# A change to a kernel

A Trainium2 kernel in raw Bass. Each change is traced through the code before it is run; then its result is given, and at the end why.

## The inputs

From the reference program:

~~~python
D_MODEL = 1024
BATCH = 1
SEQ = 256
DEPTH = 2
N_HEADS = 16
HEAD_DIM = D_MODEL // N_HEADS
D_FF = 4 * D_MODEL
N_A_LAYERS = DEPTH // 2
N_B_LAYERS = DEPTH - N_A_LAYERS
MOBA_BLOCK = 256
MOBA_TOPK = 3
MOBA_Q_CHUNK = 16
FOX_Q_BLOCK = 128
RMS_EPS = 1e-6
NEG_INF = -1e30
DEPTH_2 = 1
EXPAND = 2
D_MIX = EXPAND * D_MODEL
D_SSD = D_MIX // 2
D_MLA = D_MIX - D_SSD
SSD_HEAD_DIM = 64
SSD_HEADS = D_SSD // SSD_HEAD_DIM
SSD_GROUPS = 2
SSD_HPG = SSD_HEADS // SSD_GROUPS
SSD_STATE = 128
CONV_WIDTH = 4
CHUNK = 128
MLA_HEADS = 8
QK_NOPE = 64
QK_ROPE = 32
QK_DIM = QK_NOPE + QK_ROPE
V_HEAD = D_MLA // MLA_HEADS
Q_LORA = 384
KV_LORA = 256
ROPE_THETA = 10000.0
Q_BLOCK = 128
D_FF_2 = 2816
N_MOD = 9
EPS = 1e-6
D_CONV = D_SSD + 2 * SSD_GROUPS * SSD_STATE
IN_WIDTHS = (D_SSD, D_SSD, SSD_GROUPS * SSD_STATE, SSD_GROUPS * SSD_STATE,
             SSD_HEADS, Q_LORA, KV_LORA, QK_ROPE)
D_IN_PROJ = sum(IN_WIDTHS)
IN_SPLITS = tuple(int(v) for v in np.cumsum(IN_WIDTHS)[:-1])
def setup_inputs(seed=0):
    out = dict(first_inputs(seed))
    for name, value in second_inputs(seed + 1).items():
        if name != "x":
            out[name + "_2"] = value
    return out
def setup_inputs(seed=0):
    import zlib
    import numpy as np
    out = dict(_drawn_inputs(seed))
    spreads = {}
    factors = {'attn_norm': 8.0,
     'kv_norm': 8.0,
     'mlp_norm': 3.275,
     'final_norm': 2.708,
     'conv_b_2': 7.442,
     'd_skip_2': 7.442,
     'ssd_norm_w_2': 3.302,
     'q_norm_w_2': 8.0,
     'kv_norm_w_2': 3.142,
     'mla_norm_w_2': 3.257,
     'norm_ffn2_2': 3.438}
    for name, (base, spread) in spreads.items():
        noise = np.random.default_rng([zlib.crc32(name.encode()), seed]).standard_normal(out[name].shape)
        drawn = base * np.exp(spread * noise) if base else spread * noise
        out[name] = __import__('jax').numpy.asarray(drawn.astype(out[name].dtype))
    for name, factor in factors.items():
        out[name] = (out[name] * factor).astype(out[name].dtype)
    return out
~~~

## The kernel

This version passes the check below. Parts that the changes do not touch are left out, as marked.

~~~python
import itertools
from contextlib import ExitStack
import numpy as np
import concourse.bass as bass
from concourse import mybir
ALU = mybir.AluOpType
ACT = mybir.ActivationFunctionType
AX_X = mybir.AxisListType.X
F32 = mybir.dt.float32
F32R = mybir.dt.float32r
I32 = mybir.dt.int32
U32 = mybir.dt.uint32
P = 128
S = 256
TT = S // P
D = 1024
CT = D // P
H = 16
DH = D // H
F1 = 4096
F2 = 2816
HM = 8
# ... lines 23 to 31 left out
SEG = S + P
# ... lines 33 to 51 left out
U_TAIL = U_FFN1 + N_FFN
# ... lines 53 to 55 left out
U_Z = U_TAIL + 14
# ... lines 57 to 63 left out
FFN_BODY = 2
# ... lines 65 to 76 left out
O_PARTS = [(0, 4), (4, 7), (7, 8)]
# ... lines 78 to 88 left out
COL_A = {n: sum(k for _, k in ROWS_A[:i]) for i, (n, _) in enumerate(ROWS_A)}
# ... lines 90 to 96 left out
def build(nc, t_in, out):
    g = t_in
    with ExitStack() as ctx:
        def sb(name, shape, dt=F32):
            return ctx.enter_context(nc.sbuf_tensor(name, shape, dt))
        def sem(name):
            return ctx.enter_context(nc.semaphore(name))
# ... lines 104 to 107 left out
        xn = sb("xn", [P, TT, D])
# ... lines 109 to 119 left out
        cum = sb("cum", [P, S])
# ... lines 121 to 129 left out
        sums = sb("sums", [P, 8])
        newt = sb("newt", [P, 5, 4])
# ... lines 132 to 137 left out
        sm = sb("sm", [P, 8, TT * H])
        rowc = sb("rowc", [P, SEG], F32R)
        rowf = sb("rowf", [P, SEG])
# ... lines 141 to 147 left out
        ps = ctx.enter_context(nc.psum_tensor("ps", [P, 8, 512], F32))
# ... lines 149 to 178 left out
        cb = st[:, 8192:8192 + 2 * SEG].rearrange("p (g n) -> p g n", g=2)
        sq_scratch = st[:, 9216:10240].rearrange("p (t n) -> p t n", t=TT)
        bc = nB[:].rearrange("p (c n) -> p c n", c=4)
# ... lines 182 to 199 left out
        w_used = sem("w_used")
# ... lines 201 to 234 left out
        dstep = sem("dstep")
# ... lines 236 to 245 left out
        r_ready = sem("r_ready")
# ... lines 247 to 250 left out
        exped = sem("exped")
# ... lines 252 to 287 left out
        gate_done = sem("gate_done")
# ... lines 289 to 295 left out
        row_f = sem("row_f")
        crow_hi = sem("crow_hi")
# ... lines 298 to 310 left out
        mla_done = sem("mla_done")
# ... lines 312 to 316 left out
        z_raw = sem("z_raw")
        z_half = sem("z_half")
        krope_done = sem("krope_done")
        mla_act = sem("mla_act")
# ... lines 321 to 326 left out
        conv_out = sem("conv_out")
        xs_T = sem("xs_T")
        xs_tok = sem("xs_tok")
# ... lines 330 to 335 stand in the diff
        tiles_done = sem("tiles_done")
        dec_exp = sem("dec_exp")
        dec_m = sem("dec_m")
        y_done = sem("y_done")
        y_added = sem("y_added")
# ... lines 341 to 366 left out
        def bank(b, n=512):
            return ps[:, b, 0:n]
# ... lines 369 to 380 left out
        def up_end(n0, i, j, per, body):
            first = n0 + (1 if per == 2 else 2)
            later = n0 + per * j + (0 if per == 2 else 1)
            return first if isinstance(i, int) and i == 0 and j == 0 else i * (per * body) + later
        def outer_blocks(o):
            return o.rearrange("p (k n) -> p k n", k=3)[:, 0:3:2]
# ... lines 387 to 513 left out
        def _(pool):
            G = nc.gpsimd
            n = [0]
            def link(ins):
                n[0] += 1
                ins.then_inc(pstep, 1)
                pool.wait_ge(pstep, n[0])
# ... lines 521 to 535 left out
            G.tensor_copy(maskv[:, P:S], work[:, P:2 * P]).then_inc(const, 1)
# ... lines 537 to 543 left out
            for h in range(H):
# ... lines 545 to 547 left out
                G.tensor_scalar(bias[h], base, slope * DH ** 0.5, None, ALU.mult).then_inc(bias_done, 1)
# ... lines 549 to 553 left out
            G.tensor_tensor(place[:, 96:128], place[:, 96:128], ident[:, 96:128], ALU.add).then_inc(place_done, 1)
# ... lines 555 to 570 left out
            link(G.memset(pairs_, 0.0))
            for q in range(2):
                link(G.affine_select(out=pairs_[:, q:P:2], in_=pairs_[:, q:P:2], compare_op=ALU.not_equal, fill=1.0,
                                     base=DH, pattern=[[1, DH]], channel_multiplier=-1))
            link(G.memset(below[:], 0.0))
            link(G.affine_select(out=outer_blocks(below[:]), in_=outer_blocks(below[:]), compare_op=ALU.is_ge,
                                 fill=NEG, base=2 * DH, pattern=[[0, 2], [1, P]], channel_multiplier=-2))
            G.tensor_copy(rowc[DH:P], below[DH:P]).then_inc(tiles_done, 1)
            pool.wait_ge(tiles_done, 1)
            pool.wait_ge(sel_done, 1)
            for h in range(H):
# ... lines 582 to 590 stand in the diff
            done = [0]
            def split(n, s, size=UNIT):
                act.wait_ge(w_landed[s], landed(n, s))
                if not isinstance(n, int) or n >= RING:
                    act.wait_ge(w_used, used(n))
                A.activation(whi[:, s, 0:size], raw[:, s, 0:size], ACT.Copy).then_inc(w_hi, 1)
# ... lines 597 to 610 left out
            def spare_split(size=UNIT):
# ... lines 612 to 614 left out
                A.activation(bhf[:, 0:size], raw[:, s, 0:size], ACT.Copy).then_inc(w_hi, 1)
                done[0] += 1
            def split_half(v, first_done):
# ... lines 618 to 623 left out
                A.activation(whi[:, s, cols], raw[:, s, cols], ACT.Copy).then_inc(w_hi if v else first_done, 1)
                done[0] += v
            def square(j):
                for t in range(TT):
# ... lines 628 to 631 left out
                    A.activation(xn[:, t], x[:, t], ACT.Square, accum_out=sums[:, t:t + 1]).then_inc(sq_done, 1)
# ... lines 633 to 650 left out
            def scale_rows(idx):
                act.wait_ge(r_ready, idx + 1)
                A.activation(xn[:, 1], x[:, 1], ACT.Copy, scale=newt[:, 2, 1:2]).then_inc(xn1_done, 1)
            def gate_copy(k, factor):
                act.wait_ge(gate_ps, k + 1)
                A.activation(gB[:], banks(0, D), ACT.Copy, scale=factor).then_inc(gate_done, 1)
# ... lines 657 to 665 left out
            def root(b, t):
                act.wait_ge(m_part, 2 * b + t + 1)
                A.activation(newt[:, 1, t:t + 1], newt[:, 0, t:t + 1], ACT.Sqrt).then_inc(root_part, 1)
            def root_table():
                A.activation(newt[:, 4, 3:4], ident[:, 0:1], ACT.Sqrt)
            def half_gained(gain, shift):
                act.wait_ge(half_tr, 1)
                for c in range(2):
                    ins = A.activation(tmp2[:, 0, c * S:c * S + P], ps[:, TBANK[0], c * S:c * S + P], ACT.Identity,
                                       scale=gain(c), bias=shift(c))
                ins.then_inc(half_hi, 1)
            def part_square(b, t, v):
                cols = slice(512 * v, 512 * v + 512)
                act.wait_ge(x_part, 4 * b + 2 * t + v + 1)
                return A.activation(fscr[:, 2 * t + v] if b == 0 else xn[:, t, cols], x[:, t, cols], ACT.Square,
                                    scale=D ** -0.5, accum_out=sums[:, 2 * t + v:2 * t + v + 1])
            def entry(stage_name, gain, shift):
# ... lines 683 to 691 left out
                def half_gained(t):
                    for c0, c1 in HALF_GROUPS[t][1 - t:]:
# ... lines 694 to 697 left out
                        for c in range(c0, c1):
                            ins = A.activation(tmp2[:, c // 4, (c % 4) * P:(c % 4 + 1) * P],
                                               ps[:, HALF_BANK[t][c // 4], (c % 4) * P:(c % 4 + 1) * P], ACT.Identity,
                                               scale=gain(c), bias=shift(c))
# ... lines 702 to 713 left out
                A.activation(xn[:, 1, 512:D], (xn if b == 0 else x)[:, 1, 512:D], ACT.Copy,
                             scale=newt[:, 2, 1:2]).then_inc(xn_act, 1)
# ... lines 716 to 723 left out
            def first_h(k, t):
                act.wait_ge(h_half_T, 2 * k + t + 1)
                A.activation(hh[:, 0, :, t * P:(t + 1) * P], by_c(ps[:, 2 + t, 0:S]),
                             ACT.Copy).then_inc(h_hi if t else h_half_hi, 1)
            def part_norm(b, ahead=None):
                root_table()
                for t in range(TT):
# ... lines 731 to 740 left out
                    A.activation(xn[:, t, cols], x[:, t, cols], ACT.Copy,
                                 scale=newt[:, 2, t:t + 1]).then_inc(xn_act, 1)
            def plain(h0, j, dst):
                act.wait_ge(pv_done, h0 + 4 * (j + 1))
                A.activation(dst, by_c(bank(4 + j % 2)), ACT.Copy).then_inc(in_hi, 1)
            def head_exp(hg, h, src, scale):
# ... lines 747 to 750 left out
                A.activation(pb[:, b, 0:P], src(b)[:, 0:P], ACT.Exp, bias=nmx[:, b, 0:1], scale=scale,
                             accum_out=rs[:, 0, h:h + 1])
                A.activation(pb[:, b, P:SEG], src(b)[:, P:SEG], ACT.Exp, bias=nmx[:, b, 1:2], scale=scale,
                             accum_out=rs[:, 1, h:h + 1]).then_inc(exped, 1)
            def p_copy(hg, h):
# ... lines 756 to 758 left out
                A.activation(pt[:, h % 2], bank(2 + h % 2, SEG), ACT.Copy).then_inc(p_copied, 1)
            def w_copy(hg, h):
# ... lines 761 to 763 left out
                A.activation(pt4[:, h % 4], bank(2 + h % 2, SEG), ACT.Copy).then_inc(p_copied, 1)
            def mla_heads(h0, scale):
                for h in range(HM):
# ... lines 767 to 772 stand in the diff
                if u >= 2:
                    act.wait_ge(conv_out, u - 1)
                for q in range(2):
                    c = 2 * u + q
                    ins = A.activation(conv_buf(u)[:, q], ps[:, X_BANK[u], q * S:(q + 1) * S], ACT.Identity,
                                       scale=conv_w(3, c), bias=vA[:, COL_A["conv_b_2"] + c:COL_A["conv_b_2"] + c + 1])
                ins.then_inc(conv0, 1)
            def conv_silu(u):
                act.wait_ge(conv_acc, u + 1)
                dst = xsT[:, 2 * u:2 * u + 2] if u < 4 else bc[:, 2 * (u - 4):2 * (u - 4) + 2]
                A.activation(dst, conv_buf(u), ACT.Silu).then_inc(conv_out, 1)
            def kv_copy(half):
                act.wait_ge(w_used, U_KV[half] + 1)
                src = banks(0, 768).rearrange("p (h n) -> p h n", h=4)
                A.activation(ktok[:, 0].rearrange("p (h n) -> p h n", h=HM)[:, 4 * half:4 * half + 4, 0:NOPE],
                             src[:, :, 0:NOPE], ACT.Copy)
                A.activation(vm[:, 0].rearrange("p (h n) -> p h n", h=HM)[:, 4 * half:4 * half + 4],
                             src[:, :, NOPE:192], ACT.Copy).then_inc(mq_tok, 1)
            def block_heads(n0, h0, att):
                def p_exp(h):
                    head_exp(h0 + h, h, lambda b: bank(b, SEG), DH ** -0.5)
# ... lines 794 to 818 left out
            def tok_copy(idx, b0, dst):
                act.wait_ge(w_used, TOK_END[idx])
                act.wait_ge(r_ready, idx + 1)
                A.activation(dst, banks(b0, dst.shape[1]), ACT.Copy, scale=newt[:, 2, 0:1]).then_inc(tok_copied, 1)
            def chunk(cs, used_units, b, silu, buf, between=None):
# ... lines 824 to 828 left out
                if silu:
                    A.activation(hr, bank(b), ACT.Silu).then_inc(gated, 1)
# ... lines 831 to 833 left out
                    A.activation(hh[:, buf].rearrange("p c n -> p (c n)"), hs, ACT.Copy).then_inc(h_hi, 1)
                else:
                    A.activation(hr, bank(b), ACT.Relu).then_inc(gated, 1)
                    act.wait_ge(gated, cs1)
                    A.activation(hh[:, buf].rearrange("p c n -> p (c n)"), hr, ACT.Square).then_inc(h_hi, 1)
            def gated_chunk(cs, k, gate_used, buf, between=None):
                act.wait_ge(w_used, gate_used)
                A.activation(by_c(g_low), both(6, 1), ACT.Copy).then_inc(g_copied, 1)
# ... lines 842 to 846 left out
                A.activation(by_c(u_low), both(4, 1), ACT.Copy).then_inc(u_copied, 1)
                act.wait_ge(h_sq, cs + 1)
                A.activation(hh[:, buf].rearrange("p c n -> p (c n)"), hs, ACT.Copy).then_inc(h_hi, 1)
            def plain_chunk(cs, k, used_units, buf):
                act.wait_ge(w_used, used_units)
                A.activation(by_c(p_low), both(5, 1), ACT.Copy).then_inc(p_copied_low, 1)
# ... lines 853 to 860 left out
                A.activation(hh[:, buf].rearrange("p c n -> p (c n)"), hs, ACT.Copy).then_inc(h_hi, 1)
# ... lines 862 to 885 left out
            def swiglu(n0, c0):
# ... lines 887 to 907 left out
                last = (CH2 - 1) // FFN_BODY - 1
# ... lines 909 to 931 left out
            A.activation(whi[:, 0, 0:1024], raw[:, 0, 0:1024], ACT.Copy).then_inc(first_hi, 1)
            gained("attn0", ah, col(vA, COL_A, "attn_norm"), first=2)
            act.wait_ge(w_landed[0], 16)
            A.activation(whi[:, 0, 1024:UNIT], raw[:, 0, 1024:UNIT], ACT.Copy).then_inc(w_hi, 1)
# ... lines 936 to 951 left out
            A.activation(wfh[:], wf[:], ACT.Copy).then_inc(wf_hi, 1)
# ... lines 953 to 965 left out
            A.activation(sm[:, 2], sm[:, 1], ACT.Exp).then_inc(sp_exp, 1)
            act.wait_ge(sp_one, 1)
            A.activation(sm[:, 4], sm[:, 3], ACT.Ln).then_inc(sp_ln, 1)
            splits(U_ATT1 + U_V + 3)
            act.wait_ge(row_f, 1)
# ... lines 971 to 991 left out
            A.activation(tail[:, 0], banks(0, TAILW), ACT.Copy).then_inc(tail_act, 1)
# ... lines 993 to 1001 left out
            A.activation(sm[:, 2], sm[:, 1], ACT.Exp).then_inc(sp_exp, 1)
# ... lines 1003 to 1006 left out
            A.activation(sm[:, 4], sm[:, 3], ACT.Ln).then_inc(sp_ln, 1)
# ... lines 1008 to 1017 left out
            A.activation(qtok[:, 0], banks(0, 768), ACT.Copy).then_inc(mq_tok, 1)
# ... lines 1019 to 1028 left out
            splits(U_Z + 1)
            conv_silu(4)
            conv_tap0(5)
            splits(U_Z + 2)
            act.wait_ge(xs_T, 1)
            act.wait_ge(krope_done, 1)
            A.activation(xs[:, 0], banks(0, D), ACT.Copy).then_inc(xs_tok, 1)
            conv_silu(5)
            splits(U_Z + 3)
            act.wait_ge(w_used, U_Z + 2)
            A.activation(z[:, :, 0:512], ps[:, 6:8], ACT.Silu).then_inc(z_done, 1)
            act.wait_ge(mqk_T, 2)
            for b in range(4):
                ins = A.activation(qTm[0:QK, 2 * b:2 * b + 2], ps[0:QK, b].rearrange("p (h n) -> p h n", h=2), ACT.Copy)
            ins.then_inc(mqk_copied, 1)
            splits(U_OUT)
            mla_heads(2 * H, QK ** -0.5)
            for k, (lo, hi) in enumerate(O_PARTS):
                if k:
                    act.wait_ge(mla_sq, k)
                for t in range(TT):
                    act.wait_ge(o_ready, 2 * k + t + 1)
# ... lines 1051 to 1064 stand in the diff
                ins = A.activation(bh[:, c], ps[:, MLA_BANK[c // 2], (c % 2) * S:(c % 2 + 1) * S], ACT.Copy,
                                   scale=vA[:, w:w + 1])
                if c % 2:
                    ins.then_inc(in_hi, 1)
            act.wait_ge(ac_done, 1)
            for h in range(H):
                act.wait_ge(row_ps, h + 1)
                if h >= 2:
                    act.wait_ge(dec_m, h - 1)
# ... lines 1074 to 1079 stand in the diff
            act.wait_ge(z_raw, 2)
            A.activation(z[:, :, 512:D], z[:, :, 512:D], ACT.Silu).then_inc(z_done, 1)
            for t in range(TT):
                act.wait_ge(y_ready, t + 1)
                for gr in range(2):
                    ins = A.activation(xn[:, t, 512 * gr:512 * gr + 512], xs[:, t, 512 * gr:512 * gr + 512],
                                       ACT.Square, accum_out=sums[:, 2 * t + gr:2 * t + gr + 1])
# ... lines 1087 to 1093 left out
            gate_copy(2, 0.5)
            swiglu(U_FFN2, CHUNK0["ffn2"])
            root_table()
            for t in range(TT):
# ... lines 1098 to 1101 left out
                A.activation(x[:, t, 0:512], hs if t == 0 else hr, ACT.Copy, scale=newt[:, 2, t:t + 1]).then_inc(out_act, 1)
# ... lines 1103 to 1105 left out
        def _(dve):
# ... lines 1107 to 1109 left out
            def link(ins):
                n[0] += 1
                ins.then_inc(dstep, 1)
                dve.wait_ge(dstep, n[0])
# ... lines 1114 to 1167 left out
            def norm(j):
                dve.wait_ge(sq_done, 2 * j + 2)
                r = rstd(2, D, r_ready)
                V.tensor_scalar(xn[:, 0], x[:, 0], r[:, 0:1], None, ALU.mult).then_inc(xn_done, 1)
# ... lines 1172 to 1228 left out
            def plain(stage_name, j, hi, lo):
                dve.wait_ge(in_hi, PAIR0[stage_name] + j + 1)
                V.tensor_tensor(lo, by_c(bank(4 + j % 2)), hi.bitcast(F32), ALU.subtract).then_inc(in_ready, 1)
            def qk_copy(n0, m):
                dve.wait_ge(w_used, n0 + QK_POS[m] + 1)
                dst, quad = (qx if m % 2 else kx), m // 2
                V.tensor_tensor(dst[:, 2 * quad:2 * quad + 2], by_c(bank(QK_BANK[m])),
                                rB.unsqueeze(1).to_broadcast([P, 2, S]), ALU.mult).then_inc(qk_copied, 1)
            def tok_copy(idx, b0, dst):
                dve.wait_ge(w_used, TOK_END[idx])
                V.tensor_scalar(dst, banks(b0 + 2, dst.shape[1]), newt[:, 2, 1:2], None, ALU.mult).then_inc(tok_copied2, 1)
            def head_max(hg, h, src, scale, add=None):
# ... lines 1241 to 1245 left out
                if h >= 2:
                    dve.wait_ge(exped, hg - 1)
                V.tensor_scalar(nmx[:, b], mx[:, b], -scale, None, ALU.mult).then_inc(maxed, 1)
            def o_part(h0, lo, hi):
                dve.wait_ge(exped, h0 + hi)
                link(V.reciprocal(rinv[:, :, lo:hi], rs[:, :, lo:hi]))
                dve.wait_ge(pv_done, h0 + hi)
                half, n = lo // (HM // 2), (hi - lo) * VH
                src = lambda t: ps[:, 7, t * VH:t * VH + VH] if hi == HM else ps[:, 6 - 2 * half + t, 0:n]
                for t in range(TT):
                    V.tensor_tensor(xn[:, t, lo * VH:hi * VH].rearrange("p (h n) -> p h n", n=VH),
                                    src(t).rearrange("p (h n) -> p h n", n=VH),
                                    rinv[:, t, lo:hi].unsqueeze(2).to_broadcast([P, hi - lo, VH]),
                                    ALU.mult).then_inc(o_ready, 1)
            def block_heads(n0, h0, att, stage_name):
                scale = DH ** -0.5
                def p_max(h):
                    if att == 0:
                        dve.wait_ge(bias_done, h + 1)
                    dve.wait_ge(scored, h0 + h + 1)
                    head_max(h0 + h, h, bank(h % 2, SEG), scale, bias[h] if att == 0 else None)
                def normalise(h):
                    dve.wait_ge(exped, h0 + h + 1)
# ... lines 1269 to 1300 left out
                splits(n0 + U_V + 11)
                plain(stage_name, 3, ah[:, 6:8], al[:, 6:8])
            def mla_heads(h0, scale):
# ... lines 1304 to 1313 stand in the diff
                for k in range(1, 4):
                    for q in range(2):
                        acc = conv_buf(u)[:, q, k:S]
# ... lines 1317 to 1331 left out
            def residual(idx, t, v):
# ... lines 1333 to 1337 left out
                V.tensor_tensor(xv, xv, bank(WO_BANK[t][v]), ALU.add).then_inc(x_ready if v else x_half, 1)
# ... lines 1339 to 1374 left out
            def gained_part(idx, k, t, v):
# ... lines 1376 to 1380 left out
                V.tensor_tensor(xn[:, t, cols], x[:, t, cols], nB[:, cols], ALU.mult).then_inc(xg_part, 1)
# ... lines 1382 to 1414 left out
            def gated_part(idx, b, t, halves=(0, 1)):
                for v in halves:
# ... lines 1417 to 1419 left out
                    V.tensor_tensor(x[:, t, cols], x[:, t, cols], xn[:, t, cols], ALU.add).then_inc(x_part, 1)
# ... lines 1421 to 1536 left out
            def swiglu(n0, c0):
                k0 = 0 if n0 == U_FFN1 else CH2 - 2
                e = 0 if n0 == U_FFN1 else 1
                last = (CH2 - 1) // FFN_BODY - 1
# ... lines 1541 to 1598 left out
            def gate_copy(k, factor):
                dve.wait_ge(gate_ps, k + 1)
                V.tensor_scalar(gB[:], banks(5, D), factor, None, ALU.mult).then_inc(gate_done, 1)
# ... lines 1602 to 1610 left out
            def rows_lo(k):
                dve.wait_ge(crow_hi, k)
                V.tensor_tensor(rowc[32:32 + H], rowf[0:H], rowc[0:H].bitcast(F32), ALU.subtract).then_inc(crow_done, 1)
# ... lines 1614 to 1699 left out
            dve.wait_ge(gate_done, 1)
# ... lines 1701 to 1709 left out
            V.scalar_tensor_tensor(sm[:, 1], sm[:, 0], -1.0, sm[:, 0], ALU.mult, ALU.min).then_inc(sp_in, 1)
# ... lines 1711 to 1720 left out
            V.tensor_scalar(sm[:, 3], sm[:, 2], 1.0, None, ALU.add).then_inc(sp_one, 1)
# ... lines 1722 to 1768 left out
            V.scalar_tensor_tensor(by_t(sm[:, 6]), by_t(sm[:, 5]), -1.0,
                                   aexp[:].unsqueeze(1).to_broadcast([P, TT, H]), ALU.mult, ALU.mult).then_inc(ssd_in, 1)
# ... lines 1771 to 1785 left out
            splits(U_Z + 2)
            splits(U_Z + 3)
# ... lines 1788 to 1796 left out
            for t in range(TT):
                ins = V.tensor_tensor(by_head(xdt[:, t]), by_head(xs[:, t]),
                                      by_t(sm[:, 5])[:, t].unsqueeze(2).to_broadcast([P, H, DH]), ALU.mult)
            ins.then_inc(xdt_done, 1)
            dve.wait_ge(xdt_done, 1)
            for t in range(TT):
                ins = V.tensor_tensor(by_head(xs[:, t]), by_head(xs[:, t]),
                                hb[:, 3].unsqueeze(2).to_broadcast([P, H, DH]), ALU.mult)
# ... lines 1805 to 1827 stand in the diff
            def gate_in(t, v):
                dve.wait_ge(y_added, 2 * v + t + 1)
                cols = slice(512 * v, 512 * v + 512)
                return V.tensor_tensor(xs[:, t, cols], xs[:, t, cols], z[:, t, cols], ALU.mult)
            def mla_low(c):
                dve.wait_ge(in_hi, PAIR0["mla"] + c // 2 + 1)
                ins = V.scalar_tensor_tensor(bl[:, c], ps[:, MLA_BANK[c // 2], (c % 2) * S:(c % 2 + 1) * S],
# ... lines 1835 to 1842 stand in the diff
                V.scalar_tensor_tensor(pb[:, h % 2], tb[:, h % 2], 1.0, cb[:, h // CT], ALU.min,
                                       ALU.mult).then_inc(dec_m, 1)
                if h in LOW_HEAD:
# ... lines 1846 to 1851 stand in the diff
                gate_in(t, 0)
            dve.wait_ge(y_done, H)
            dve.wait_ge(z_done, 2)
# ... lines 1855 to 1859 left out
            for t in range(TT):
                for gr in range(2):
                    half = xs[:, t, 512 * gr:512 * gr + 512]
                    ins = V.tensor_scalar(half, half, r[:, 2 * t + gr:2 * t + gr + 1], None, ALU.mult)
# ... lines 1864 to 1870 left out
            dve.wait_ge(gate_done, 3)
            dve.wait_ge(nb_landed, 32)
            def scaled_out(t):
                V.scalar_tensor_tensor(x[:, t, 512:D], x[:, t, 512:D], newt[:, 2, t:t + 1], nB[:, 512:D],
# ... lines 1875 to 1887 left out
        def _(pe):
            T = nc.tensor
            def unit_wait(n):
                if isinstance(n, int):
                    pe.wait_ge(w_lo, n + 1)
                else:
                    pe.wait_ge(w_lo, n[1] * 6 + (n[0] + 1))
            def a_unit(n, s, b, xh, xl, stage_name=None):
# ... lines 1896 to 1898 left out
                for c0 in range(0, CT, step):
# ... lines 1900 to 1912 left out
                    else:
                        unit_wait(n)
# ... lines 1915 to 1919 left out
            def entry_unit(n, s, b, xh, xl, stage_name, within=None):
                unit_wait(n)
# ... lines 1922 to 1934 left out
            def first_half_units(n, e, within):
                tt, gate_o, up_o = slice(0, P), ps[:, 4, 0:S], ps[:, 4, S:2 * S]
                wh, wl = w_view(whi, slot(n + 1), CT, AW), w_view(wlo, slot(n + 1), CT, AW)
                unit_wait(n)
# ... lines 1939 to 1951 left out
                for c in range(CT):
                    if c == 4:
                        within()
                        unit_wait(n + 1)
# ... lines 1956 to 1973 left out
            def half_unit(n, s, b, xh, xl, m, stage_name=None):
                unit_wait(n)
# ... lines 1976 to 1984 left out
            def last_d_unit(n, s, xh, xl, c0):
                unit_wait(n)
# ... lines 1987 to 1995 left out
            def last_units(units, ready, between_halves=None):
                end = len(units) - 1
                def part(u, t, v, k, row):
# ... lines 1999 to 2003 left out
                for u in range(end + 1):
                    pe.wait_ge(*ready[u])
                    unit_wait(units[u][0])
# ... lines 2007 to 2035 left out
            def d_unit(n, s, b0, kn, width, xh, xl, c0, first, last, stage_name=None, per_t=2, halves=None):
                if halves is None:
                    unit_wait(n)
                wh, wl = w_view(whi, s, kn, width), w_view(wlo, s, kn, width)
                for k in range(kn):
                    c = c0 + k
                    if halves is not None:
                        if k == 0:
                            pe.wait_ge(down_lo, halves)
                        else:
                            unit_wait(n)
# ... lines 2047 to 2079 left out
            def r_rows(k):
                pe.wait_ge(r_ready, k + 1)
                for t in range(TT):
                    ins = T.transpose(ps[:, 3, S + t * P:S + (t + 1) * P], newt[:, 2, t:t + 1].to_broadcast([P, P]),
                                      ident[:])
                ins.then_inc(rrow_ps, 1)
            def token_T(e, t):
                for c in range(CT):
                    if c == 0 and t == 0:
                        pe.wait_ge(xn_first, e + 1)
                    elif c == 0:
                        pe.wait_ge(xn_dve, 2 * e + 1)
                    elif c == 4 and t == 1:
                        pe.wait_ge(xn_act, 3 * e + 1)
                    ins = T.transpose(ps[:, HALF_BANK[t][c // 4], (c % 4) * P:(c % 4 + 1) * P],
                                      xn[:, t, c * P:(c + 1) * P], ident[:])
                    if c % 4 == 3:
                        ins.then_inc(rows_T0, 1)
            def h_T(e, t, c0):
                if t == 0:
                    pe.wait_ge(sq_half, e + 1)
                else:
                    pe.wait_ge(h_sq, c0 + 1)
# ... lines 2103 to 2113 stand in the diff
                def values(h):
                    pe.wait_ge(p_copied, h0 + h + 1)
                    half, hc = divmod(h, HM // 2)
                    if h == 0:
                        pe.wait_ge(z_done, 1)
                    elif hc == 0:
                        pe.wait_ge(z_raw, 1)
                    cols = slice(hc * VH, (hc + 1) * VH)
                    pth = pt[:, h % 2]
                    v = [vm[:, t, h * VH:(h + 1) * VH] for t in range(TT)]
                    o = [ps[:, 6 - 2 * half + t, cols] for t in range(TT)]
                    if h == HM - 1:
                        pe.wait_ge(o_ready, 2)
                        o = [ps[:, 7, t * VH:t * VH + VH] for t in range(TT)]
                    T.matmul(o[0], pth[:, 0:P], v[0], start=True, stop=True)
                    T.matmul(o[1], pth[:, P:S], v[0], start=True, stop=False)
                    T.matmul(o[1], pth[:, S:SEG], v[1], start=False, stop=True).then_inc(pv_done, 1)
                for h in range(HM):
                    weights_T(h)
                    if h + 2 < HM:
# ... lines 2134 to 2139 stand in the diff
                tt = slice(t * P, (t + 1) * P)
                xh, xl = (hh[:, c // 2, c % 2, tt], hl[:, c // 2, c % 2, tt]) if c < 6 else (ah[:, c, tt], al[:, c, tt])
                o = bank(WO_BANK[t][v])
                T.matmul(o, xh, wh[:, c % 4], start=first, stop=False)
                T.matmul(o, xh, wl[:, c % 4], start=False, stop=False)
                return T.matmul(o, xl, wh[:, c % 4], start=False, stop=last)
            def block_heads(n0, h0, att, stage_name, qh, ql):
                def scores(h):
                    if h:
                        pe.wait_ge(exped, h0 + h)
                    pe.wait_ge(qk_copied, 8 * att + 2 * (h // 4) + 2)
                    if att:
                        for odd in range(2):
                            r = slice(DH * odd, DH * odd + DH)
                            T.matmul(bank(odd, SEG), selq[r, h + odd:h + odd + 1].to_broadcast([DH, P]), rowc[r],
# ... lines 2155 to 2157 left out
                    for odd in range(2):
                        head_score(h + odd, slice(P, SEG), slice(0, S), not att, True).then_inc(scored, 1)
                def weights_T(h):
                    pe.wait_ge(p_normed, h0 + h + 1)
                    if h >= 2:
                        pe.wait_ge(p_copied, h0 + h - 1)
# ... lines 2164 to 2168 left out
                def values(h):
                    pe.wait_ge(p_copied, h0 + h + 2)
# ... lines 2171 to 2179 left out
                    for o, w, v in pair:
                        T.matmul(o[:, P:S], v[1], w[:, S:SEG], start=False, stop=True).then_inc(pv_done, 1)
# ... lines 2182 to 2210 left out
                unit_wait(n0 + 12)
# ... lines 2212 to 2227 left out
                unit_wait(n0 + 13)
# ... lines 2229 to 2249 left out
            def gate_rows(k, b):
                pe.wait_ge(a_out, 1)
                for c in range(CT):
                    gate_c = modT[:, k, 2 * CT + c:2 * CT + c + 1].to_broadcast([P, P])
                    ins = T.transpose(ps[:, b[c // 4], (c % 4) * P:(c % 4 + 1) * P], gate_c, ident[:])
                ins.then_inc(gate_ps, 1)
# ... lines 2256 to 2343 left out
            def swiglu(n0, c0, stage_name, gates):
# ... lines 2345 to 2353 left out
                last = (CH2 - 1) // FFN_BODY - 1
                def body(i):
                    st_ = isinstance(i, int)
                    for j in range(FFN_BODY):
                        u = n0 + 2 + 3 * j + (3 * FFN_BODY * i if st_ else 0)
                        if st_ and i == 0 and j == 0:
# ... lines 2360 to 2363 left out
                            pe.wait_ge(gate_done, gates)
# ... lines 2365 to 2428 left out
            for u in range(3):
                if u == 2:
# ... lines 2431 to 2433 left out
                    T.matmul(ps[0:H, 3, P:S], lf[:, 1], cum[:, 0:P], start=False, stop=True).then_inc(crow_ps, 1)
# ... lines 2435 to 2466 left out
            unit_wait(U_TAIL)
# ... lines 2468 to 2477 left out
                a_unit(U_X[u], slot(U_X[u]), X_BANK[u], ah, al)
            def z_unit(u):
                v, k = divmod(u, 2)
# ... lines 2481 to 2491 stand in the diff
                return ins
            def heads_T(src):
                for h in range(HM):
# ... lines 2495 to 2502 left out
            transposes(xn, [(lat_done, 1)] * TT, [0, 1, 2], 5)
# ... lines 2504 to 2518 left out
            pe.wait_ge(conv_out, 4)
# ... lines 2520 to 2534 left out
            unit_wait(U_Z + 2)
            z_part(2, 0, bank(4), True, False)
            z_part(2, 1, bank(5), True, True).then_inc(w_used, 1)
# ... lines 2538 to 2546 stand in the diff
            T.matmul(ps[:, 2, H:2 * H], cum[:, P:S], a[:, 0], start=True, stop=False)
# ... lines 2548 to 2573 stand in the diff
                if h + 2 < H:
                    decay_rows(h + 2)
# ... lines 2576 to 2582 stand in the diff
                m_, v = pb[:, h % 2], [xdt[:, t, h * DH:(h + 1) * DH] for t in range(TT)]
# ... lines 2584 to 2589 stand in the diff
            transposes(xs, [(y_ready, TT + t + 1) for t in range(TT)])
            d_unit(U_OUT + 3, slot(U_OUT + 3), 0, 2, D, bh, bl, 6, False, False)
            d_unit(U_OUT + 4, slot(U_OUT + 4), 0, 2, D, ah, al, 0, False, False, "ssd")
            last_units([(U_OUT + 5 + q, ah, al, 2 + 2 * q) for q in range(3)],
# ... lines 2594 to 2617 left out
~~~

## The check

Each version is built for the chip and then run in the instruction-level simulator with its race detector on. The run must end, and the outputs must be finite and agree with the reference within bounds. A version can fail by a data race, a semaphore race, a deadlock, NaN or inf, wrong values, a read of memory that it has not written, or a refusal by the build. The simulator fills memory that was never written with NaN and refuses most reads of bytes that still belong to an earlier tile.

## Change 1, to the kernel above

~~~diff
--- before.py
+++ after.py
@@ -330,6 +330,7 @@
         cb_ps = sem("cb_ps")
         cb_copied = sem("cb_copied")
         cb_done = sem("cb_done")
+        cb_masked = sem("cb_masked")
         ac_ps = sem("ac_ps")
         ac_done = sem("ac_done")
         row_ps = sem("row_ps")
@@ -582,9 +583,9 @@
                 G.tensor_tensor(seltile[h], pairs_, selr[:, h:h + 1].bitcast(F32).to_broadcast([P, P]),
                                 ALU.add).then_inc(tiles_done, 1)
             pool.wait_ge(cb_copied, 1)
-            for gr in range(2):
-                G.tensor_tensor(outer_blocks(cb[:, gr]), outer_blocks(cb[:, gr]),
-                                cum[:, 0:P].unsqueeze(1).to_broadcast([P, 2, P]), ALU.mult).then_inc(cb_done, 1)
+            pool.wait_ge(mla_done, 1)
+            G.tensor_tensor(outer_blocks(cb[:, 1]), outer_blocks(cb[:, 1]),
+                            cum[:, 0:P].unsqueeze(1).to_broadcast([P, 2, P]), ALU.mult).then_inc(cb_masked, 1)
         @block.scalar
         def _(act):
             A = nc.scalar
@@ -767,6 +768,9 @@
                     head_exp(h0 + h, h, lambda b: bank(b, SEG), scale)
                     if h:
                         p_copy(h0 + h - 1, h - 1)
+                    if h == 2:
+                        act.wait_ge(row_f, 2)
+                        A.activation(rowc[0:H], rowf[0:H], ACT.Copy).then_inc(crow_hi, 1)
                 p_copy(h0 + HM - 1, HM - 1)
             def conv_tap0(u):
                 act.wait_ge(w_used, U_X[u] + 1)
@@ -1051,14 +1055,8 @@
                     ins = A.activation(sq_scratch[:, t, 0:(hi - lo) * VH], xn[:, t, lo * VH:hi * VH], ACT.Square,
                                        accum_out=sums[:, 2 * k + t:2 * k + t + 1])
                 ins.then_inc(mla_sq, 1)
-            act.wait_ge(row_f, 2)
-            A.activation(rowc[0:H], rowf[0:H], ACT.Copy).then_inc(crow_hi, 1)
-            act.wait_ge(cb_ps, 1)
-            for gr in range(2):
-                ins = A.activation(cb[:, gr], bank(gr, SEG), ACT.Copy)
-            ins.then_inc(cb_copied, 1)
-            act.wait_ge(r_ready, 3)
-            A.activation(xn[:, 1], xn[:, 1], ACT.Copy, scale=newt[:, 2, 1:2]).then_inc(mla_act, 1)
+            act.wait_ge(cb_ps, 2)
+            A.activation(cb[:, 1], bank(1, SEG), ACT.Copy).then_inc(cb_copied, 1)
             def mla_gain(c):
                 act.wait_ge(tr_done, TR0["mla"] + c // 2 + 1)
                 w = COL_A["mla_norm_w_2"] + c
@@ -1074,6 +1072,9 @@
                 b = h % 2
                 A.activation(tb[:, b, 0:S], bank(b, S), ACT.Exp, bias=nac[:, 0, h:h + 1])
                 A.activation(tb[:, b, S:SEG], ps[:, b, S:SEG], ACT.Exp, bias=nac[:, 1, h:h + 1]).then_inc(dec_exp, 1)
+                if h == 0:
+                    act.wait_ge(r_ready, 3)
+                    A.activation(xn[:, 1], xn[:, 1], ACT.Copy, scale=newt[:, 2, 1:2]).then_inc(mla_act, 1)
                 if h in GAIN_HEAD:
                     mla_gain(GAIN_HEAD.index(h))
             splits(U_OUT + 2)
@@ -1304,10 +1305,22 @@
                 for h in range(HM):
                     dve.wait_ge(scored, h0 + h + 1)
                     head_max(h0 + h, h, bank(h % 2, SEG), scale)
-                    if h == 2:
+                    if h == 1:
+                        dve.wait_ge(ac_ps, 1)
+                        V.tensor_scalar(sm[:, 7], bank(2, TT * H), -1.0, None, ALU.mult).then_inc(ac_done, 1)
+                        V.tensor_copy(rowf[0:H, 0:S], ps[0:H, 3, 0:S])
+                        V.tensor_copy(rowf[0:H, S:SEG], ps[0:H, 3, P:S]).then_inc(row_f, 1)
+                    if h == 3:
                         dve.wait_ge(z_half, 1)
                         V.tensor_copy(z[:, :, 512:D], ps[:, 4:6]).then_inc(z_raw, 1)
-                for part in O_PARTS:
+                    if h == 4:
+                        rows_lo(1)
+                o_part(h0, *O_PARTS[0])
+                dve.wait_ge(cb_ps, 1)
+                V.tensor_copy(cb[:, 0, P:S], ps[:, 0, P:S])
+                V.tensor_tensor(outer_blocks(cb[:, 0]), outer_blocks(bank(0, SEG)),
+                                cum[:, 0:P].unsqueeze(1).to_broadcast([P, 2, P]), ALU.mult).then_inc(cb_done, 1)
+                for part in O_PARTS[1:]:
                     o_part(h0, *part)
             def conv_taps(u):
                 dve.wait_ge(conv0, u + 1)
@@ -1805,23 +1818,15 @@
             link(ins)
             splits(U_OUT)
             mla_heads(2 * H, QK ** -0.5)
-            dve.wait_ge(ac_ps, 1)
-            V.tensor_copy(rowf[0:H, 0:S], ps[0:H, 3, 0:S])
-            V.tensor_copy(rowf[0:H, S:SEG], ps[0:H, 3, P:S]).then_inc(row_f, 1)
-            V.tensor_scalar(sm[:, 7], bank(2, TT * H), -1.0, None, ALU.mult).then_inc(ac_done, 1)
             dve.wait_ge(mla_sq, 2)
             link(V.tensor_tensor(sums[:, 0:2], sums[:, 0:2], sums[:, 2:4], ALU.add))
             dve.wait_ge(mla_sq, 3)
-            V.tensor_tensor(sums[:, 0:2], sums[:, 0:2], sums[:, 4:6], ALU.add).then_inc(dstep, 1)
-            n[0] += 1
-            rows_lo(1)
-            dve.wait_ge(dstep, n[0])
+            link(V.tensor_tensor(sums[:, 0:2], sums[:, 0:2], sums[:, 4:6], ALU.add))
             r = rstd(2, D, r_ready)
             V.tensor_scalar(xn[:, 0], xn[:, 0], r[:, 0:1], None, ALU.mult).then_inc(mla_done, 1)
             dve.wait_ge(w_used, U_Z + 4)
             dve.wait_ge(z_raw, 1)
-            V.tensor_tensor(z[:, 1, 512:D], z[:, 1, 512:D], bank(4), ALU.add).then_inc(z_raw, 1)
-            gate_copy(1, 1.0)
+            V.tensor_tensor(z[:, 1, 512:D], z[:, 1, 512:D], bank(5), ALU.add).then_inc(z_raw, 1)
             def add_in(t, v):
                 cols = slice(512 * v, 512 * v + 512)
                 V.tensor_tensor(xs[:, t, cols], xs[:, t, cols], bank(Y_BANK[v][t]), ALU.add).then_inc(y_added, 1)
@@ -1835,8 +1840,10 @@
                                              gcol("mla_norm_w_2")(c), bh[:, c].bitcast(F32), ALU.mult, ALU.subtract)
                 if c % 2:
                     ins.then_inc(in_ready, 1)
-            dve.wait_ge(cb_done, 2)
+            dve.wait_ge(cb_done, 1)
             for h in range(H):
+                if h == CT:
+                    dve.wait_ge(cb_masked, 1)
                 dve.wait_ge(dec_exp, h + 1)
                 if h >= 2:
                     dve.wait_ge(y_done, h - 1)
@@ -1846,6 +1853,7 @@
                     mla_low(LOW_HEAD.index(h))
                 if h in (10, 12):
                     add_in((h - 10) // 2, 0)
+            gate_copy(1, 1.0)
             splits(U_OUT + 2)
             dve.wait_ge(z_done, 1)
             for t in range(TT):
@@ -2103,11 +2111,21 @@
                 for c in range(2):
                     ins = T.transpose(ps[:, 2 + t, c * P:(c + 1) * P], hs[:, t * S + c * P:t * S + (c + 1) * P], ident[:])
                 ins.then_inc(h_half_T, 1)
+            def cb_group(gr):
+                pe.wait_ge(exped, 2 * H + HM - 1 + gr)
+                pe.wait_ge(conv_out, 6)
+                b_g, c_g = bc[:, gr], bc[:, 2 + gr]
+                T.matmul(ps[:, gr, 0:S], b_g[:, 0:P], c_g, start=True, stop=True)
+                T.matmul(ps[:, gr, S:SEG], b_g[:, P:S], c_g[:, P:S], start=True, stop=True).then_inc(cb_ps, 1)
             def mla_heads(h0):
                 def weights_T(h):
                     pe.wait_ge(exped, h0 + h + 1)
                     if h >= 2:
                         pe.wait_ge(p_copied, h0 + h - 1)
+                    elif h:
+                        pe.wait_ge(row_f, 2)
+                    else:
+                        pe.wait_ge(ac_done, 1)
                     for k in range(3):
                         ins = T.transpose(ps[:, 2 + h % 2, k * P:(k + 1) * P], pb[:, h % 2, k * P:(k + 1) * P], ident[:])
                     ins.then_inc(p_tr, 1)
@@ -2134,6 +2152,10 @@
                         mla_score(h + 2).then_inc(scored, 1)
                     if h:
                         values(h - 1)
+                    if h == 1:
+                        z_part(3, 0, bank(4), False, True, (3,)).then_inc(z_half, 1)
+                    if h == HM - 2:
+                        cb_group(0)
                 values(HM - 1)
             def wo_part(n, t, v, c, first, last):
                 wh, wl = w_view(whi, slot(n), 4, 512), w_view(wlo, slot(n), 4, 512)
@@ -2481,11 +2503,11 @@
                 if k == 0:
                     pe.wait_ge(conv_acc, 6 if v else 3)
                 d_unit(U_Z + u, slot(U_Z + u), 6 - 2 * v, 4, 512, ah, al, 4 * k, k == 0, k == 1, per_t=1)
-            def z_part(u, t, o, first, last):
+            def z_part(u, t, o, first, last, chunks=range(4)):
                 n, c0 = U_Z + u, 4 * (u % 2)
                 wh, wl = w_view(whi, slot(n), 4, 512), w_view(wlo, slot(n), 4, 512)
                 tt = slice(t * P, (t + 1) * P)
-                for k in range(4):
+                for k in chunks:
                     T.matmul(o, ah[:, c0 + k, tt], wh[:, k], start=(first and k == 0), stop=False)
                     T.matmul(o, ah[:, c0 + k, tt], wl[:, k], start=False, stop=False)
                     ins = T.matmul(o, al[:, c0 + k, tt], wh[:, k], start=False, stop=(last and k == 3))
@@ -2538,9 +2560,6 @@
             pe.wait_ge(mqk_copied, 1)
             for h in range(2):
                 mla_score(h).then_inc(scored, 1)
-            unit_wait(U_Z + 3)
-            z_part(3, 0, bank(4), False, True).then_inc(z_half, 1)
-            mla_heads(2 * H)
             pe.wait_ge(ssd_in, 1)
             a = sm[:, 6].rearrange("p (t h) -> p t h", t=TT)
             T.matmul(ps[:, 2, 0:H], cum[:, 0:P], a[:, 0], start=True, stop=True)
@@ -2548,26 +2567,22 @@
             T.matmul(ps[:, 2, H:2 * H], cum[:, 0:P], a[:, 1], start=False, stop=True)
             T.matmul(ps[0:H, 3, 0:S], a[:, 0], cum[:], start=True, stop=False)
             T.matmul(ps[0:H, 3, P:S], a[:, 1], cum[:, 0:P], start=False, stop=True).then_inc(ac_ps, 1)
-            pe.wait_ge(conv_out, 6)
-            for gr in range(2):
-                b_g, c_g = bc[:, gr], bc[:, 2 + gr]
-                T.matmul(ps[:, gr, 0:S], b_g[:, 0:P], c_g, start=True, stop=True)
-                ins = T.matmul(ps[:, gr, S:SEG], b_g[:, P:S], c_g[:, P:S], start=True, stop=True)
-            ins.then_inc(cb_ps, 1)
+            unit_wait(U_Z + 3)
+            z_part(3, 0, bank(4), False, False, (0, 1, 2))
+            mla_heads(2 * H)
+            cb_group(1)
             pe.wait_ge(o_ready, 4)
-            z_part(3, 1, bank(4), True, True).then_inc(w_used, 1)
-            gate_rows(1, (5, 6))
+            z_part(3, 1, bank(5), True, True).then_inc(w_used, 1)
             pe.wait_ge(crow_done, 1)
-            pe.wait_ge(cb_copied, 1)
             pe.wait_ge(tiles_done, H + 1)
             def decay_rows(h):
                 if h >= 2:
                     pe.wait_ge(dec_exp, h - 1)
                 T.matmul(bank(h % 2, SEG), seltile[h], rowc[:], start=True, stop=True).then_inc(row_ps, 1)
-            for h in range(2):
-                decay_rows(h)
-            pe.wait_ge(row_f, 2)
-            pe.wait_ge(z_raw, 2)
+            pe.wait_ge(cb_done, 1)
+            decay_rows(0)
+            pe.wait_ge(cb_copied, 1)
+            decay_rows(1)
             transposes(xn, [(mla_done, 1), (mla_act, 1)], MLA_BANK)
             pe.wait_ge(xdt_done, 1)
             for h in range(H):
@@ -2576,7 +2591,7 @@
                 pe.wait_ge(dec_m, h + 1)
                 half, hc = divmod(h, 8)
                 if h == 0:
-                    pe.wait_ge(gate_done, 2)
+                    pe.wait_ge(z_raw, 2)
                 elif hc == 0:
                     pe.wait_ge(in_ready, PAIR0["mla"] + 2)
                 cols = slice(hc * DH, (hc + 1) * DH)
@@ -2584,6 +2599,9 @@
                 T.matmul(ps[:, Y_BANK[half][0], cols], m_[:, 0:P], v[0], start=True, stop=True)
                 T.matmul(ps[:, Y_BANK[half][1], cols], m_[:, P:S], v[0], start=True, stop=False)
                 T.matmul(ps[:, Y_BANK[half][1], cols], m_[:, S:SEG], v[1], start=False, stop=True).then_inc(y_done, 1)
+                if h == 13:
+                    pe.wait_ge(y_added, 2)
+                    gate_rows(1, (5, 6))
             pe.wait_ge(in_ready, PAIR0["mla"] + 4)
             for u in range(3):
                 d_unit(U_OUT + u, slot(U_OUT + u), 0, 2, D, bh, bl, 2 * u, u == 0, False)
~~~

### Trace

1. Hunks in order.
- New semaphore `cb_masked`.
- Pool: masks only `cb[:, 1]`, waits `cb_copied` 1 and `mla_done` 1, no longer raises `cb_done`.
- ACT: `rowc[0:H]` copy moves to MLA head 2; only `cb[:, 1]` is copied, after `cb_ps` 2; the `xn[:, 1]` scale moves behind decay head 0.
- DVE: `ac_ps` reads (banks 2, 3) move to head 1, `z_raw` to head 3, `rows_lo(1)` to head 4; group 0 of `cb` is built from bank 0 after the first `o_part`; z's second add reads bank 5; `gate_copy(1, 1.0)` moves behind the decay loop; `cb_masked` is waited at h = 8.
- PE: `cb_group`, new waits in `weights_T`, chunked `z_part`, ac matmuls before the heads, `z_part(3, 1)` in bank 5, `gate_rows` at h = 13, changed waits around the decays.

2. ac matmuls into banks 2 and 3. Is either bank still unread? They follow `pe.wait_ge(mqk_copied, 1)`; ACT's increment sits on the last of the copies for b = 0..3, so all four banks are drained. `ssd_in` is raised by DVE before its `splits(U_Z + 2)`, ahead of its `mla_heads`; no cycle there.

3. Can `weights_T` overwrite them? h0 = 32. weights_T(0) writes bank 2 after `ac_done` 1, raised by the DVE read of bank 2. weights_T(1) writes bank 3 after `row_f` 2, raised by the later of the two bank 3 reads. weights_T(2) onward use `p_copied`. Every bank has its reader closed.

4. Deadlock in the first head trips. PE: scores 0 and 1, ac, z chunks 0..2, then weights_T(0), waiting on `exped` 33 and `ac_done`. DVE: head_max(0), head_max(1), `ac_ps` (already issued), `ac_done`, `row_f` 2. Nothing of DVE h = 1 needs weights_T(0). ACT h = 2: exp 2, p_copy 1 (needs weights_T(1), which needs `row_f` 2), then the rowc copy raising `crow_hi`. DVE h = 3 waits `z_half`, raised in PE trip 1 after values(0), which needs `p_copied` 33 and `z_done` 1. DVE h = 4 needs `scored` 37 from PE trip 2, then `crow_hi`. That trip needs `exped` 35 and `p_copied` 33, neither of which waits on DVE h = 4. No cycle.

5. Is `rows_lo(1)` with `crow_hi` 1 a stale count while `row_f` is at 2? The PE waits `crow_done` 1 for this same use, so rows_lo and its increment belong to this stage alone; how the earlier `row_f` 1 is consumed is in left-out lines. The copy and its subtraction keep their relative order: rowf (DVE), rowc hi (ACT after `row_f` 2), rowc lo (DVE after `crow_hi`).

6. z accumulation. `z_part(2, 0, bank(4), True, False)` opens bank 4; chunks (0, 1, 2) run with start False and last False; chunk (3,) has `last and k == 3` true, so it stops. Between them values(0) writes banks 6 and 7 only. The skill's PSUM page says first_mm clears only its own bank, so bank 4's partial sum survives. DVE copies `ps[:, 4:6]` after `z_half`; values(4) writes bank 4 after `z_raw` 1. Weights of unit U_Z+3 stay until `z_part(3, 1)` raises `w_used`.

7. `cb_group(0)` runs in PE trip 6, waiting `exped` 39: head 6, the last score in bank 0, has been exponentiated. `cb_group(1)` waits 40: head 7, bank 1. Counts are 1 then 2. DVE waits `cb_ps` 1 and reads only bank 0; ACT waits 2 and reads bank 1. Could DVE's earlier position cause a cycle? values(7) waits `o_ready` 2, raised by the first `o_part` before DVE waits on `cb_ps`; that part needs only `pv_done` 36. cb_group(0) precedes values(6) and depends on no later `o_part`. It closes.

8. Operands of the new DVE pair: one PSUM input `outer_blocks(bank(0, SEG))` of [P, 2, 128], with `cum` broadcast in SBUF, output fp32 SBUF. Legal under the one-PSUM-input rule. Columns 0:128 and 256:384 come from the product and 128:256 from the copy, so all 384 are written. The storage is `st` columns 8192 to 8960, clear of `sq_scratch` at 9216. Whether another tensor in `st` is live there during the MLA heads rests on left-out lines.

9. Readers of `cb`. DVE h = 0..7 uses group 0 after `cb_done` 1, on its own FIFO engine. h = 8 uses group 1 after `cb_masked`, whose chain goes through `cb_copied` to ACT's middle block. Pool's extra wait, `mla_done` 1, is raised by DVE before the decay loop, so it cannot block. No printed waiter still asks `cb_done` for 2; the DMA queue's waits are left out, including any guarding reuse of `nB` under `bc`.

10. decay_rows(0) overwrites bank 0 after `cb_done` 1; decay_rows(1) overwrites bank 1 after `cb_copied` 1. rowc is complete through `crow_done` and `tiles_done`. The ACT scale at h = 0 needs `row_ps` 1 and `r_ready` 3. PE asks for `mla_act` only in the transposes that follow both decay rows, so ACT is never waiting behind it.

11. The removed transposes guards, `row_f` 2 and `z_raw` 2. MLA_BANK is unprinted. Banks 2 and 3 were last read by p_copy, and values(7) waits `p_copied` 40. Bank 4 is read by o_part(4, 7), covered by `o_ready` 4. Bank 7's o_part(7, 8) precedes `mla_done` on DVE. Bank 5 alone holds z_part(3, 1), and z was moved there; the old `gate_done` guard and the new `z_raw` 2 at h = 0 both fit Y half 0 sitting in banks 5 and 6. z_part(3, 1) itself enters bank 5 after `o_ready` 4, when o_part(4, 7) has read it.

12. gate_rows at h = 13 waits `y_added` 2. DVE raises these at h = 10 and 12, and PE's h = 13 already needs `dec_m` 14, issued later on DVE. DVE h = 15 needs `y_done` 14, issued before gate_rows. Then `gate_copy(1)` reads banks 5 and 6; the later xs transposes wait on `y_ready`, which comes after it in DVE order. No cycle and no overwrite.

13. Ranking: no fault is certain or shown possible by the printed lines. The riskiest access is cb_group(0) writing bank 0 during the heads, closed by `pe.wait_ge(exped, 2 * H + HM - 1 + gr)`, with its reader closed by `pe.wait_ge(cb_done, 1)`. What remains open lies in the unprinted layout of `st` and the DMA queue's waits. The forecast is a pass.

Verdict before the run: it passes the check (chance of passing: 79 in 100).

### Result

The version passed the check. It also gave the right result on a Trainium2 chip.

## Why change 1 passed

A near version failed with a data race:

~~~text
PsumBankConflict: PSUM bank conflict (core 0): Activation READ(ps) and the earlier DVE READ(ps) both use PSUM bank 0, partitions 0-31, and nothing orders them: the earlier instruction is DVE instruction #1012 and engine Activation is only synchronized with DVE instructions through #1008.
Prior Instruction I-4243 : DVE TensorTensor wait:S[cb_ps]>=1 out=[dt.float32@stage_set+8192:[[11264, 128], [256, 2], [1, 128]]] in=[dt.float32@ps_set:[[4096, 128], [256, 2], [1, 128]], dt.float32@cum_set:[[256, 128], [0, 2], [1, 128]]] op=AluOpType.mult  update:S[cb_done]++1
[cut]
~~~

From that version to this one:

~~~diff
--- before.py
+++ after.py
@@ -583,5 +583,5 @@
                 G.tensor_tensor(seltile[h], pairs_, selr[:, h:h + 1].bitcast(F32).to_broadcast([P, P]),
                                 ALU.add).then_inc(tiles_done, 1)
-            pool.wait_ge(cb_copied, 2)
+            pool.wait_ge(cb_copied, 1)
             pool.wait_ge(mla_done, 1)
             G.tensor_tensor(outer_blocks(cb[:, 1]), outer_blocks(cb[:, 1]),
@@ -773,6 +773,4 @@
                         A.activation(rowc[0:H], rowf[0:H], ACT.Copy).then_inc(crow_hi, 1)
                 p_copy(h0 + HM - 1, HM - 1)
-                act.wait_ge(cb_ps, 1)
-                A.activation(cb[:, 0, P:S], ps[:, 0, P:S], ACT.Copy).then_inc(cb_copied, 1)
             def conv_tap0(u):
                 act.wait_ge(w_used, U_X[u] + 1)
@@ -1320,4 +1318,5 @@
                 o_part(h0, *O_PARTS[0])
                 dve.wait_ge(cb_ps, 1)
+                V.tensor_copy(cb[:, 0, P:S], ps[:, 0, P:S])
                 V.tensor_tensor(outer_blocks(cb[:, 0]), outer_blocks(bank(0, SEG)),
                                 cum[:, 0:P].unsqueeze(1).to_broadcast([P, 2, P]), ALU.mult).then_inc(cb_done, 1)
@@ -1844,7 +1843,5 @@
             dve.wait_ge(cb_done, 1)
             for h in range(H):
-                if h == 0:
-                    dve.wait_ge(cb_copied, 1)
-                elif h == CT:
+                if h == CT:
                     dve.wait_ge(cb_masked, 1)
                 dve.wait_ge(dec_exp, h + 1)
@@ -2583,8 +2580,7 @@
                     pe.wait_ge(dec_exp, h - 1)
                 T.matmul(bank(h % 2, SEG), seltile[h], rowc[:], start=True, stop=True).then_inc(row_ps, 1)
-            pe.wait_ge(cb_copied, 1)
             pe.wait_ge(cb_done, 1)
             decay_rows(0)
-            pe.wait_ge(cb_copied, 2)
+            pe.wait_ge(cb_copied, 1)
             decay_rows(1)
             transposes(xn, [(mla_done, 1), (mla_act, 1)], MLA_BANK)
~~~

The easiest place to break is the read of bank 0 after `cb_group(0)`. The group needs its middle columns copied and its outer columns masked, and both come from PSUM bank 0.

This version gives both reads to DVE: `V.tensor_copy(cb[:, 0, P:S], ps[:, 0, P:S])`, then the `V.tensor_tensor` that raises `cb_done`. Two reads on DVE's one FIFO queue cannot collide with each other. ACT waits `act.wait_ge(cb_ps, 2)` and reads `bank(1, SEG)` only. `decay_rows(0)`, which feeds ACT's next read of bank 0, follows `pe.wait_ge(cb_done, 1)`.

The near version had ACT copy `ps[:, 0, P:S]` after `act.wait_ge(cb_ps, 1)`, the same count DVE's multiply waited for. The message names that multiply, I-4243, and an unordered Activation READ of bank 0. Its text for the Activation side is cut, so the ACT copy is the likely partner.

The rule is in the message and in the Trainium skill's PSUM page: ScalarE and VectorE reads of one bank and quadrant at once collide, even at disjoint columns. The near version's later `cb_copied` waits ordered the results, not the two reads.

The trace in hindsight. The forecast was right. Step 7 decided it, with "DVE waits `cb_ps` 1 and reads only bank 0; ACT waits 2 and reads bank 1", completed by step 10 on `cb_done`; it did not name read against read as the hazard.

False in step 7: "that part needs only `pv_done` 36"; `o_part` first has `dve.wait_ge(exped, h0 + hi)`, so `exped` 36 too. Its no-cycle finding stands.

Steps 5, 8, 9 and 11 leaned on left-out lines: the earlier `row_f` use, the layout of `st`, the DMA queue's waits, `MLA_BANK`, and a guess that Y half 0 sits in banks 5 and 6. The pass shows none of them fails in this run.

To carry over. When work on one PSUM bank is divided between ScalarE and VectorE, check that something orders even their reads; a shared wait on the producing matmul does not, and disjoint columns do not help.
